# A change to a kernel

A Trainium2 kernel in raw Bass for eight cores. Each change is traced through the code before it is run; then its result is given, and at the end why.

## The inputs

From the reference program:

~~~python
D_MODEL = 2048
BATCH = 4
SEQ = 4096
DEPTH = 2
N_MIXERS = 2
N_MLA_LAYERS = (DEPTH + 1) // 2
N_CONV_LAYERS = DEPTH // 2
MLA_HEADS = 16
QK_NOPE_DIM = 128
QK_ROPE_DIM = 64
V_HEAD_DIM = 128
Q_LORA_RANK = 512
KV_LORA_RANK = 512
MLA_LATENT_DIM = Q_LORA_RANK + KV_LORA_RANK + QK_ROPE_DIM
ROPE_THETA = 10000.0
CONV_WIDTH = 3
D_FF = 4 * D_MODEL
Q_BLOCK = 128
NORM_EPS = 1e-6
N_MOD = 6
kernel_name = "hybrid_mla_shortconv_adaln_sandwich"
def setup_inputs(seed: int = 0) -> dict:
    key = jax.random.key(seed)
    ks = jax.random.split(key, 20)
    f32 = jnp.float32
    def nrm(k, shape, fan_in, mult=1.0):
        return jax.random.normal(k, shape, f32) * (mult * fan_in ** -0.5)
    x = jax.random.normal(ks[0], (BATCH, SEQ, D_MODEL), f32)
    c = jax.random.normal(ks[1], (BATCH, D_MODEL), f32)
    offsets = jax.random.randint(ks[2], (BATCH, 1), 0, 1024, dtype=jnp.int32)
    positions = jnp.arange(SEQ, dtype=jnp.int32)[None, :] + offsets
    w_mod = nrm(ks[3], (DEPTH, D_MODEL, N_MOD * D_MODEL), D_MODEL, 0.5)
    b_mod = 0.02 * jax.random.normal(ks[4], (DEPTH, N_MOD * D_MODEL), f32)
    norm_g = 1.0 + 0.05 * jax.random.normal(ks[5], (DEPTH, 4, D_MODEL), f32)
    mla_w_in = nrm(ks[6], (N_MLA_LAYERS, D_MODEL, MLA_LATENT_DIM), D_MODEL)
    mla_g_q = 1.0 + 0.05 * jax.random.normal(ks[7], (N_MLA_LAYERS, Q_LORA_RANK), f32)
    mla_g_kv = 1.0 + 0.05 * jax.random.normal(ks[8], (N_MLA_LAYERS, KV_LORA_RANK), f32)
    mla_w_uq = nrm(ks[9], (N_MLA_LAYERS, Q_LORA_RANK, MLA_HEADS, QK_NOPE_DIM + QK_ROPE_DIM), Q_LORA_RANK)
    mla_w_ukv = nrm(ks[10], (N_MLA_LAYERS, KV_LORA_RANK, MLA_HEADS, QK_NOPE_DIM + V_HEAD_DIM), KV_LORA_RANK)
    mla_w_o = nrm(ks[11], (N_MLA_LAYERS, MLA_HEADS * V_HEAD_DIM, D_MODEL), MLA_HEADS * V_HEAD_DIM)
    conv_w_in = nrm(ks[12], (N_CONV_LAYERS, D_MODEL, 3 * D_MODEL), D_MODEL)
    conv_w = nrm(ks[13], (N_CONV_LAYERS, CONV_WIDTH, D_MODEL), CONV_WIDTH)
    conv_w_out = nrm(ks[14], (N_CONV_LAYERS, D_MODEL, D_MODEL), D_MODEL)
    mlp_w_up = nrm(ks[15], (DEPTH, D_MODEL, D_FF), D_MODEL)
    mlp_w_down = nrm(ks[16], (DEPTH, D_FF, D_MODEL), D_FF)
    return {"x": x, "c": c, "positions": positions, "w_mod": w_mod, "b_mod": b_mod,
            "norm_g": norm_g, "mla_w_in": mla_w_in, "mla_g_q": mla_g_q, "mla_g_kv": mla_g_kv,
            "mla_w_uq": mla_w_uq, "mla_w_ukv": mla_w_ukv, "mla_w_o": mla_w_o,
            "conv_w_in": conv_w_in, "conv_w": conv_w, "conv_w_out": conv_w_out,
            "mlp_w_up": mlp_w_up, "mlp_w_down": mlp_w_down}
~~~

## The kernel

This version passes the check below. Parts that the changes do not touch are left out, as marked.

~~~python
import math
from contextlib import ExitStack
import numpy as np
import concourse.bass as bass
import concourse.mybir as mybir
from concourse.bass_utils import run_bass_kernel_spmd
F32 = mybir.dt.float32
BF16 = mybir.dt.bfloat16
I32 = mybir.dt.int32
AF = mybir.ActivationFunctionType
ALU = mybir.AluOpType
D = 2048
SEQ = 4096
NH = 16
EPS = 1e-6
SCALE = (128 + 64) ** -0.5
NEG = -30000.0
TW = 1028
ENGS = ("pe", "act", "dve", "pool", "sp")
DMA_POOL = 16
SEM_ROT = 30000
N_ROT = 3
class Buf:
    __slots__ = ("name", "w", "r", "dead")
    def __init__(self, name=""):
        self.name = name
        self.w = None
        self.r = []
        self.dead = False
class Op:
    __slots__ = ("eng", "fn", "deps", "dma", "sem", "val", "signal", "prev")
    def __init__(self, eng, fn, dma):
        self.eng = eng
        self.fn = fn
        self.deps = []
        self.dma = dma
        self.sem = None
        self.val = 0
        self.signal = dma
        self.prev = None
class Ctx:
    def __init__(self, nc, stack):
        self.nc = nc
        self.cnt_sems = {e: [stack.enter_context(nc.semaphore(f"c_{e}_{i}")) for i in range(N_ROT)]
                         for e in ("pe", "act", "dve", "pool")}
        self.cnt = {e: 0 for e in ENGS}
        self.dma_sems = {e: [stack.enter_context(nc.semaphore(f"d_{e}_{i}")) for i in range(DMA_POOL)]
                         for e in ("sp", "pool", "act")}
        self.dma_i = {e: 0 for e in ENGS}
        self.dma_last = {e: {} for e in ENGS}
class Prog:
    def __init__(self, ctx):
        self.ctx = ctx
        self.q = {e: [] for e in ENGS}
    def op(self, eng, name, reads, writes, *a, dma=False, **kw):
        o = Op(eng, (name, a, kw), dma)
        deps = []
# ... lines 58 to 83 left out
        return o
    def dma(self, eng, out, in_, reads=(), writes=(), **kw):
        return self.op(eng, "dma_start", reads, writes, dma=True, out=out, in_=in_, **kw)
    def mm(self, out, lhsT, rhs, start, stop, reads, writes, **kw):
        return self.op("pe", "matmul", reads, writes, out, lhsT=lhsT, rhs=rhs, start=start, stop=stop, **kw)
    def act(self, out, in_, func, reads, writes, **kw):
        return self.op("act", "activation", reads, writes, out=out, in_=in_, func=func, **kw)
    def acopy(self, out, in_, reads, writes):
        return self.op("act", "copy", reads, writes, out=out, in_=in_)
    def vcopy(self, out, in_, reads, writes):
        return self.op("dve", "tensor_copy", reads, writes, out=out, in_=in_)
    def tt(self, out, in0, in1, op, reads, writes, eng="dve"):
        return self.op(eng, "tensor_tensor", reads, writes, out=out, in0=in0, in1=in1, op=op)
    def ts(self, out, in0, s1, op0, reads, writes, s2=None, op1=None):
        kw = {} if op1 is None else {"op1": op1}
        return self.op("dve", "tensor_scalar", reads, writes, out=out, in0=in0, scalar1=s1, scalar2=s2, op0=op0, **kw)
    def stt(self, out, in0, s, in1, op0, op1, reads, writes):
        return self.op("dve", "scalar_tensor_tensor", reads, writes, out=out, in0=in0, scalar=s, in1=in1,
                       op0=op0, op1=op1)
# ... lines 103 to 123 left out
            def wait(sem, val):
                k = id(sem)
                if waited.get(k, 0) >= val:
                    return
                waited[k] = val
                eng.wait_ge(sem, val)
# ... lines 130 to 163 left out
class Tile:
    def __init__(self, handle, bufs):
        self.h = handle
        self.b = bufs
    def __getitem__(self, k):
        return self.h[k]
class Mem:
    def __init__(self, nc):
        self.nc = nc
        self.live = []
        self.n = 0
    def new(self, name, off, shape, dt, nb=1):
        size = (4 if dt in (F32, I32) else 2)
        for s in shape[1:]:
            size *= s
        assert off >= 16512 and off + size <= 229344 and off % 4 == 0, (name, off, size)
        assert size % nb == 0
        part = size // nb
        bufs = []
        gone = []
        for i in range(nb):
            lo, hi = off + i * part, off + (i + 1) * part
            b = Buf(f"{name}.{i}")
            seen = {}
            for ent in self.live:
                if ent[0] < hi and lo < ent[1]:
                    old = ent[2]
                    for o in ([old.w] if old.w is not None else []) + old.r:
                        seen[id(o)] = o
                    gone.append(ent)
            last = {}
            for o in seen.values():
                if o.dma:
                    b.r.append(o)
                else:
                    last.setdefault(o.eng, []).append(o)
            for os in last.values():
                b.r.extend(os)
            bufs.append(b)
        end = off + size
        for ent in gone:
            ent[2].dead = True
        left = []
        for lo, hi, b in self.live:
            if lo < end and off < hi:
                if lo < off:
                    left.append((lo, off, b))
                if hi > end:
                    left.append((end, hi, b))
            else:
                left.append((lo, hi, b))
        self.live = left
        for i, b in enumerate(bufs):
            self.live.append((off + i * part, off + (i + 1) * part, b))
        self.n += 1
        h = self.nc.alloc_sbuf_tensor_at(f"{name}_{self.n}", list(shape), dt, offset=off)
        return Tile(h, bufs)
    def split(self, tile, n):
        old, = tile.b
        lo, hi = [ent[:2] for ent in self.live if ent[2] is old][0]
        self.live = [ent for ent in self.live if ent[2] is not old]
        tile.b = [Buf(f"{old.name}/{k}") for k in range(n)]
        for b in tile.b:
            b.r = list(old.r)
            self.live.append((lo, hi, b))
def view(ap, dims):
    return bass.AP(ap.tensor, ap.offset, [list(ap.ap[0])] + [list(d) for d in dims])
def build(stop_after=99):
    nc = bass.Bass("TRN2", target_bir_lowering=False)
    def din(name, shape, dt=F32):
        return nc.dram_tensor(name, list(shape), dt, kind="ExternalInput")
# ... lines 235 to 256 left out
    out = nc.dram_tensor("out", [2, 16, 128, 2, 512], F32, kind="ExternalOutput")
    xrA = nc.dram_tensor("xrA", [2, 16, 128, TW], F32, kind="Internal")
    xrB = nc.dram_tensor("xrB", [2, 16, 128, TW], F32, kind="Internal")
    xrC = nc.dram_tensor("xrC", [2, 16, 128, 1024], F32, kind="Internal")
    yd = nc.dram_tensor("yd", [16, 128, TW], F32, kind="Internal")
    wob = nc.dram_tensor("wob", [16, 128, 16, 128], BF16, kind="Internal")
    oTd = nc.dram_tensor("oTd", [16, 128, 2, 512], BF16, kind="Internal")
    with ExitStack() as top:
        ctx = Ctx(nc, top)
        ps = top.enter_context(nc.psum_tensor("ps", [128, 8, 512], F32))
        PB = [Buf(f"ps{i}") for i in range(8)]
        P = Prog(ctx)
        M = Mem(nc)
        c0 = [16512]
        def const(name, shape, dt, nb=1):
            size = (4 if dt in (F32, I32) else 2)
            for s in shape[1:]:
                size *= s
            t = M.new(name, c0[0], shape, dt, nb)
            c0[0] += (size + 31) // 32 * 32
            assert c0[0] <= 22656
            return t
# ... lines 279 to 283 left out
        onesD = const("onesD", [128, 128], F32)
# ... lines 285 to 290 left out
        vec = const("vec", [128, 12, 16], F32, 12)
# ... lines 292 to 300 left out
        KB, HF, INVF, SHF = (cst[:, k:k + 1] for k in range(4))
# ... lines 302 to 311 left out
        def mod_load(i, v, kc, slot):
            P.dma("pool", slot[:], w_mod.ap()[i, kc * 128:(kc + 1) * 128, v * D:(v + 1) * D], writes=slot.b)
        def mod_mm(kc, slot, bank):
            for j in range(16):
                P.mm(ps[:, bank, 2 * j:2 * j + 2], slot[:, j * 128:(j + 1) * 128], chl[:, kc, :], kc == 0 and j == 0,
                     kc == 15, slot.b + chl.b, [PB[bank]], skip_group_check=True)
# ... lines 318 to 371 left out
        for kc in range(16):
# ... lines 373 to 376 left out
        for kc in range(16):
# ... lines 378 to 383 left out
        def prep_steps(b):
# ... lines 385 to 389 left out
            X = xh[b % 2]
            def load(kp):
                src = (xo if own else xp).ap()[s, :, 2 * kp:2 * kp + 2, :]
                t = xpc[kp % 4]
                P.dma("sp", t[:, :, 0:w], src, writes=t.b)
# ... lines 395 to 412 left out
            P.tt(accx[:, 0, 0:w], accx[:, 0, 0:w], accx[:, 1, 0:w], ALU.add, accx.b, accx.b)
        def drain(g):
            for _ in g:
                pass
        def step(g):
            next(g, None)
        p67 = [PB[6], PB[7]]
        def rms(dst, src_ps, rd, wr):
            P.act(dst, src_ps, AF.Ln, rd + eps.b, wr, bias=eps[:])
            P.act(dst, dst, AF.Exp, wr, wr, scale=-0.5)
        def xsum(b):
            w2 = 257 if b % 2 == 0 else 256
            for hf in range(2):
                P.mm(ps[:, 6 + hf, 0:w2], onesD[:], accx[:, 0, hf * w2:(hf + 1) * w2], True, True,
                     accx.b + onesD.b, [PB[6 + hf]])
            t = rst[b % 2]
            rms(t[:, 0:2 * w2].rearrange("p (a n) -> p a n", a=2), ps[:, 6:8, 0:w2], p67, t.b)
        bank = [0]
        def unit_kv(b, m):
            p = bank[0]
            bank[0] = (p + 1) % 6
            o = 2 if b % 2 == 0 else 0
            X = xh[b % 2]
            for kc in range(16):
                P.mm(ps[:, p, :], w_in[:, kc, m * 128:(m + 1) * 128], X[:, kc, o:o + 512], kc == 0, kc == 15,
                     [w_in.b[kc // 4], X.b[kc]], [PB[p]])
            return p, rst[b % 2][:, o:o + 512]
        def unit_q(b, m):
            p = bank[0] = (bank[0] + 1) // 2 * 2 % 6
            bank[0] = (p + 2) % 6
            X = xh[b % 2]
            for kc in range(16):
                for hf in range(2):
                    P.mm(ps[:, p + hf, 0:257], w_in[:, kc, m * 128:(m + 1) * 128], X[:, kc, 257 * hf:257 * hf + 257],
                         kc == 0, kc == 15, [w_in.b[kc // 4], X.b[kc]], [PB[p + hf]])
            return p
        def lat_sq(j, v, vb, m, n):
            q = accl if j == 0 else sql[j % 2]
            P.act(q[:, 0:n], v, AF.Square, [vb] + blat.b, q.b, bias=blat[:, m:m + 1])
            P.act(v, v, AF.Identity, [vb] + bglat.b + glat.b, [vb], scale=glat[:, m:m + 1], bias=bglat[:, m:m + 1])
            if j > 0:
                P.tt(accl[:, 0:n], accl[:, 0:n], q[:, 0:n], ALU.add, accl.b + q.b, accl.b)
        def bias_lat():
            P.vcopy(bhl[:, 0, :], vec[:, 0, :], [vec.b[0]], bhl.b)
            P.tt(tmp16[:], vec[:, 0, :], bhl[:, 0, :], ALU.subtract, [vec.b[0]] + bhl.b, tmp16.b)
            P.vcopy(bhl[:, 1, :], tmp16[:], tmp16.b, bhl.b)
            for m in range(9):
                for kc in range(16):
                    P.mm(ps[:, 6, 2 * m:2 * m + 2], w_in[:, kc, m * 128:(m + 1) * 128],
                         bhl[:, :, kc], kc == 0, kc == 15, [w_in.b[kc // 4]] + bhl.b, [PB[6]])
            P.vcopy(blat[:], ps[:, 6, 0:18:2], [PB[6]], blat.b)
            P.tt(blat[:], blat[:], ps[:, 6, 1:18:2], ALU.add, [PB[6]] + blat.b, blat.b)
            P.tt(bglat[:], blat[:], glat[:], ALU.mult, blat.b + glat.b, bglat.b)
        drain(prep_steps(0))
        for kc in range(16):
# ... lines 468 to 470 left out
        def kv_chain(b):
            s = b // 2
            blk = 2 * s + (b % 2)
            def sums():
                P.mm(ps[:, 6, :], onesL[:], accl[:, 0:512], True, True, accl.b + onesL.b, [PB[6]])
                r = r2[rcount[0] % 2]
                rcount[0] += 1
                rms(r[:, 0:512], ps[:, 6, :], [PB[6]], r.b)
                for j in range(4):
                    P.tt(c_kvT[:, j, blk * 512:(blk + 1) * 512], vkv[:, j, :], r[:, 0:512], ALU.mult,
                         [vkv.b[j]] + r.b, [c_kvT.b[blk]])
            def rope():
                P.mm(ps[:, 7, :], fold[:], vr[:], True, True, fold.b + vr.b, [PB[7]])
                P.acopy(krT[:, blk * 512:(blk + 1) * 512], ps[:, 7, :], [PB[7]], [krT.b[blk]])
            return sums, rope
        def q_chain(b):
            s = b // 2
            def sums():
                for hf in range(2):
                    P.mm(ps[:, 6 + hf, 0:257], onesL[:], accl[:, 257 * hf:257 * hf + 257], True, True,
                         accl.b + onesL.b, [PB[6 + hf]])
                r = r2[rcount[0] % 2]
                rcount[0] += 1
                rms(r[:, 0:514].rearrange("p (a n) -> p a n", a=2), ps[:, 6:8, 0:257], p67, r.b)
                for j in range(4):
                    P.tt(cqT[:, j, s, :], vq[:, j, :], r[:, 0:514], ALU.mult, [vq.b[j]] + r.b, [cqT.b[j]])
            return sums
        def late_bias():
            nonlocal c_kvT, cqT, krT, sql, r2
            for kc in range(16):
                mod_mm(kc, mring[kc], 7)
            mod_vec(0, 0, 7)
            bias_lat()
            sql = [M.new("sql", 215840 + 2080 * k, [128, 516], F32) for k in range(2)]
            r2 = [M.new("r2", 222080 + 2080 * k, [128, 516], F32) for k in range(2)]
            c_kvT = M.new("c_kvT", 22656, [128, 4, SEQ], BF16)
            M.split(c_kvT, 8)
            cqT = M.new("cqT", 55424, [128, 4, 4, 514], BF16, 4)
            krT = M.new("krT", 71936, [128, SEQ], BF16, 8)
        def mms(b, u):
            return unit_kv(b, u) if u < 5 else (unit_q(b, u), None)
        def evac(b, u, p, rs):
            rb = rst[b % 2].b
            if u < 4:
                P.tt(vkv[:, u, :], ps[:, p, :], rs, ALU.mult, [PB[p]] + rb, [vkv.b[u]])
            elif u == 4:
                P.tt(vr[:], ps[:, p, :], rs, ALU.mult, [PB[p]] + rb, vr.b)
            else:
                P.tt(vq[:, u - 5, :].rearrange("p (a n) -> p a n", a=2), ps[:, p:p + 2, 0:257],
                     rst[b % 2][:, 0:514].rearrange("p (a n) -> p a n", a=2), ALU.mult,
                     [PB[p], PB[p + 1]] + rb, [vq.b[u - 5]])
        def lat(b, u):
            s = b // 2
            if u < 4:
                lat_sq(u, vkv[:, u, :], vkv.b[u], u, 512)
            elif u == 4:
                cs, cb = (CSq[:, s, 2:514], CSq.b[s]) if b % 2 == 0 else (CSo[:, s, :], CSo.b[s])
                P.stt(vr[:], vr[:], blat[:, 4:5], cs, ALU.add, ALU.mult, vr.b + blat.b + [cb], vr.b)
            else:
                lat_sq(u - 5, vq[:, u - 5, :], vq.b[u - 5], u, 514)
# ... lines 531 to 592 left out
        def load_wat(h):
            if wat[h % 2] is None:
                wat[h % 2] = M.new("wat", 211712 + 4096 * (h % 2), [128, 4, 512], BF16)
            t = wat[h % 2]
            P.dma("pool", t[:], wat_d.ap()[h], writes=t.b)
        fb = [0]
        def proj_atoms(h):
            k = h % 2
            W = wat[k]
# ... lines 602 to 652 left out
        PT = [M.new("PT", 219904 + 1024 * k, [128, 512], BF16) for k in range(4)]
# ... lines 654 to 659 left out
        def mod_atoms():
            for n, (i, v, kc) in enumerate(mjobs):
                while mpos[0] < min(len(mjobs), n + 8):
                    m = mpos[0]
                    mod_load(*mjobs[m], mr[m % 8])
                    mpos[0] += 1
                mod_mm(kc, mr[n % 8], 3)
                if kc == 15:
                    mod_vec(i, v, 3)
                yield
        mg = mod_atoms()
        ocount = [0]
        def o_evac(h, s, hf):
            i = ocount[0] % 2
            L, R, O = lst[i], lrc[i], osb[i]
            bk, c = 4 + hf, slice(2 * hf, 2 * hf + 2)
            o = ps[:, bk, 0:258].rearrange("p (t c) -> p t c", t=2)
            P.ts(L[:, c], o[:, :, 128], 1e-30, ALU.max, [PB[bk]], L.b)
            P.op("dve", "reciprocal", L.b, R.b, out=R[:, c], in_=L[:, c])
            P.tt(O[:, c, :], o[:, :, 0:128], view(R[:, c], [[1, 2], [0, 128]]), ALU.mult, [PB[bk]] + R.b, [O.b[hf]])
        def o_out(h, s, i):
            O = osb[i]
            b = 6 + fb[0] % 2
            fb[0] += 1
            for t in range(4):
                P.mm(ps[:, b, 128 * t:128 * t + 128], O[:, t, :], identb[:], True, True, [O.b[t // 2]] + identb.b, [PB[b]])
            if s < 2:
                P.acopy(oTg0[:, h, 514 * s + 2:514 * s + 514], ps[:, b, :], [PB[b]], [oTg0.b[h]])
            else:
                P.acopy(oTs[i][:], ps[:, b, :], [PB[b]], oTs[i].b)
                P.dma("act", oTd.ap()[h, :, s - 2, :], oTs[i][:], reads=oTs[i].b, writes=[BoTd[h]])
        hchunks = [c for c in range(32) if c // 4 != 6]
        def halo_atoms(h):
# ... lines 693 to 706 left out
            for i, c in enumerate(hchunks):
                P.mm(ps[:, b, 0:8], V[:, c, 0:128], ph[:, 8 * i:8 * i + 8], i == 0, i == 27, [V.b[c // 4]] + ph.b,
                     [PB[b]], skip_group_check=True)
                P.mm(ps[:, b, 8:16], oneb[:], ph[:, 8 * i:8 * i + 8], False, i == 27, oneb.b + ph.b,
                     [PB[b]], skip_group_check=True)
            P.ts(rc[:], ps[:, b, 8:16], 1e-30, ALU.max, [PB[b]], rc.b)
            P.op("dve", "reciprocal", rc.b, rc.b, out=rc[:], in_=rc[:])
            P.tt(oTh[:, h, :], ps[:, b, 0:8], rc[:], ALU.mult, [PB[b]] + rc.b, [oTh.b[h]])
            if h == NH - 1:
                for s in range(2):
# ... lines 717 to 719 left out
        for h in range(NH):
            for s in range(4):
                lst_ = [(8 * j + c, "f") for j in range(s) for c in range(8)]
                lst_ += [(8 * s + 4 + c, "o") for c in range(4)]
                lst_ += [(8 * s + c, c) for c in range(4)]
                for n_, (c, kind) in enumerate(lst_):
                    chunks.append((h, s, c, kind, n_ == 0))
        NCH = len(chunks)
        perh = NCH // NH
        def emit_S(n):
# ... lines 730 to 733 left out
            pt = PT[n % 4]
            j = kind if kind not in ("f", "o") else 0
            w = 512 - 128 * j
            own = kind not in ("f", "o")
            P.mm(ps[:, sb, 0:w], K[:, c * 128:(c + 1) * 128], qn[:, s, 2 + 128 * j:514], True, False,
                 [K.b[c // 4], qn.b[s]], [PB[sb]], skip_group_check=own)
            P.mm(ps[:, sb, 0:w], krT[:, c * 128:(c + 1) * 128], q2[:, s, 2 + 128 * j:514], False, True,
                 [krT.b[c // 4], q2.b[s]], [PB[sb]], skip_group_check=own)
            if own:
                P.mm(ps[:, sb, 0:128], identb[:], trib[:], False, True, identb.b + trib.b, [PB[sb]],
                     skip_group_check=True)
            bias = KB if kind == "o" else 0.0
            P.act(pt[:, 0:w], ps[:, sb, 0:w], AF.Exp, [PB[sb]] + (cst.b if kind == "o" else []), pt.b,
                  scale=SCALE, bias=bias)
        def emit_PV(n):
            h, s, c, kind, first = chunks[n]
            V = Vt[h % 2]
            pt = PT[n % 4]
            j = kind if kind not in ("f", "o") else 0
            for t in range(j, 4):
                bk, oc = 4 + t // 2, 129 * (t % 2)
                P.mm(ps[:, bk, oc:oc + 129], pt[:, 128 * (t - j):128 * (t - j) + 128], V[:, c, :],
                     first and t in (0, 2), t == kind, pt.b + [V.b[c // 4]], [PB[bk]], skip_group_check=True)
        emit_S(0)
        emit_S(1)
# ... lines 759 to 761 left out
        NATOM = 27
        for n in range(NCH):
            h, s, c, kind, first = chunks[n]
            nn = n % perh
            if nn == 40:
                P.dma("pool", wob.ap()[h], wo_d.ap()[h], writes=[Bwob[h]])
            if nn == 0:
                pgen = proj_atoms(h + 1) if h + 1 < NH else iter(())
# ... lines 770 to 773 left out
            if nn == perh - 2:
                drain(pgen)
            if n + 2 < NCH:
                emit_S(n + 2)
# ... lines 778 to 786 left out
            md += 160.5 / NCH
            if md >= 1.0 and not first:
                step(mg)
                md -= 1.0
            since = 0 if first else since + 1
            if pend is not None and since == 2:
                o_out(*pend)
                pend = None
# ... lines 795 to 801 left out
        o_out(*pend)
        drain(mg)
        units = [wob.ap()[dm] for dm in range(16)] * 2
        def mlp_units(l):
            u = []
            for q in range(4):
                u += [wup_d.ap()[l, q * 16 + f] for f in range(16)]
                u += [wdn_d.ap()[l, q, dm] for dm in range(16)]
            return u * 2
        conv_units = [wci_d.ap()[m, s_] for m in range(16) for s_ in (1, 2, 0)] + [wco_d.ap()[dm] for dm in range(16)]
        units += mlp_units(0) + conv_units * 2 + mlp_units(1)
        ring = [None] * 8
        NU = len(units)
        ui = [0, 0]
        def wload():
            i = ui[0]
            if i >= NU:
                return
            ui[0] += 1
            k = (i + 5) % 8
            if ring[k] is None:
                ring[k] = M.new("wr", 154240 + 4096 * k, [128, 16, 128], BF16)
            P.dma("pool", ring[k][:], units[i], reads=[Bwob[i % 16]] if i < 32 else [], writes=ring[k].b)
        def next_w():
            i = ui[1]
            ui[1] += 1
            while ui[0] < min(NU, i + 8):
                wload()
            return ring[(i + 5) % 8]
        T = [M.new("T", 187008 + 4128 * k, [128, TW], F32) for k in range(10)]
        rl, sq, sqd, a1, a2, xr_, hx = T[0:2], T[2], T[3], T[4:6], T[6], T[7:9], T[9]
        Y = [None]
        def newY(w):
            Y[0] = M.new("Y", 22656, [128, 16, w], F32, 16)
        A_OFF, B_OFF = 88448, 121344
        nset = [0]
        def mm_unit(W, rhs, rbufs, w):
            nb, nw = (4, 257) if w == TW else (2, 512)
            nsets = 8 // nb
            s0 = nb * (nset[0] % nsets)
            nset[0] += 1
            for kc in range(16):
                for j in range(nb):
                    P.mm(ps[:, s0 + j, 0:nw], W[:, kc, :], rhs(kc, j, nw), kc == 0, kc == 15, W.b + [rbufs[kc]],
                         [PB[s0 + j]])
            return ps[:, s0:s0 + nb, 0:nw], [PB[s0 + j] for j in range(nb)]
        def flat(ap, w):
            n = 4 if w == TW else 2
            return ap.rearrange("p (a n) -> p a n", a=n)
        def ysum(acc, w):
            nb, nw = (4, 257) if w == TW else (2, 512)
            s0 = nb * (nset[0] % (8 // nb))
            nset[0] += 1
            for j in range(nb):
                P.mm(ps[:, s0 + j, 0:nw], onesD[:], acc[:, j * nw:(j + 1) * nw], True, True, acc.b + onesD.b,
                     [PB[s0 + j]])
            rms(flat(acc[:, 0:w], w), ps[:, s0:s0 + nb, 0:nw], [PB[s0 + j] for j in range(nb)], acc.b)
        def sq_add(acc, dm, src, sbufs, scratch, w, eng="dve"):
            if dm == 0:
                P.act(acc[:, 0:w], src, AF.Square, sbufs, acc.b)
                return lambda: None
            P.act(scratch[:, 0:w], src, AF.Square, sbufs, scratch.b)
            return lambda: P.tt(acc[:, 0:w], acc[:, 0:w], scratch[:, 0:w], ALU.add, acc.b + scratch.b, acc.b, eng=eng)
        def post(g, gate, rstd, w, xsrc, xbufs, xdst, dbufs, from_yd=None, wx=None, need2=True):
            def load(dm):
                t = xr_[dm % 2]
                if wx is None:
                    P.dma("sp", t[:, 0:w], xsrc(dm), reads=xbufs(dm), writes=t.b)
                else:
                    P.dma("sp", t[:, 0:w].rearrange("p (a n) -> p a n", a=2), xsrc(dm), reads=xbufs(dm), writes=t.b)
            def yload(dm):
                t = hx
                P.dma("sp", t[:, 0:w], yd.ap()[dm, :, 0:w], reads=[from_yd[dm]], writes=t.b)
            load(0)
            if from_yd is not None:
                yload(0)
            prev = None
            for dm in range(16):
                if dm + 1 < 16:
                    load(dm + 1)
                x = xr_[dm % 2]
                if from_yd is None:
                    y, yb = Y[0][:, dm, 0:w], [Y[0].b[dm]]
                else:
                    y, yb = hx[:, 0:w], hx.b
                if prev is not None:
                    add = sq_add(a2, dm - 1, prev[0], prev[1], sq, w)
                P.stt(y, y, vec[:, gate, dm:dm + 1], rstd[:, 0:w], ALU.mult, ALU.mult, yb + [vec.b[gate]] + rstd.b, yb)
                if from_yd is None:
                    P.tt(y, y, x[:, 0:w], ALU.add, yb + x.b, yb)
                    src, sb_ = y, yb
                else:
                    P.tt(x[:, 0:w], y, x[:, 0:w], ALU.add, yb + x.b, x.b)
                    src, sb_ = x[:, 0:w], x.b
                    if dm + 1 < 16:
                        yload(dm + 1)
                if need2:
                    P.dma("sp", xdst(dm), src, reads=sb_, writes=dbufs(dm))
                else:
                    P.dma("sp", xdst(dm), src.rearrange("p (a n) -> p a n", a=2), reads=sb_)
                if need2:
                    if prev is not None:
                        add()
                    prev = (src, sb_)
                    if from_yd is not None:
                        add = sq_add(a2, dm, src, sb_, sq, w)
                        add()
                        prev = None
                yield
            if need2:
                if prev is not None:
                    sq_add(a2, 15, prev[0], prev[1], sq, w)()
                yield
                ysum(a2, w)
        def hpass(dst, av, bv, w, src=None, sbufs=None, tmp=None):
            def load(kc):
                t = xr_[kc % 2]
                P.dma("sp", t[:, 0:w], src(kc), reads=sbufs(kc), writes=t.b)
            if src is not None:
                load(0)
            for kc in range(16):
                if src is not None:
                    if kc + 1 < 16:
                        load(kc + 1)
# ... lines 926 to 928 left out
                t = tmp[kc % len(tmp)]
                P.stt(t[:, 0:w], x, vec[:, av, kc:kc + 1], a2[:, 0:w], ALU.mult, ALU.mult, xb + [vec.b[av]] + a2.b, t.b)
                P.act(dst[:, kc, 0:w], t[:, 0:w], AF.Identity, t.b + [vec.b[bv]], [dst.b[kc]], bias=vec[:, bv, kc:kc + 1])
                yield
        def mk_rhs(t, w):
            return lambda kc, j, nw: t[:, kc, j * nw:(j + 1) * nw]
        def dbl(name):
            return [[Buf(f"{name}{g}_{dm}") for dm in range(16)] for g in range(2)]
        BxA, BxB, BxC = dbl("xA"), dbl("xB"), dbl("xC")
        Byd = [Buf(f"yd{dm}") for dm in range(16)]
        def x_in(g):
            return lambda dm: xo.ap()[2 * g:2 * g + 2, :, dm, :].rearrange("s p t -> p s t")
        def piece(d, g):
            return lambda dm: d.ap()[g, dm]
        def bufs(bb, g):
            return lambda dm: [bb[g][dm]]
        newY(TW)
        bg = iter(())
# ... lines 947 to 949 left out
        for g in range(2):
            if g == 1:
                oT = oTg1
                hT = M.new("hT", B_OFF, [128, 16, TW], BF16, 16)
                def o_bg():
                    yield from post(0, 2, a1[0], TW, x_in(0), lambda dm: [], piece(xrA, 0), bufs(BxA, 0), wx=2)
                    yield from hpass(hT, 4, 3, TW, tmp=[hx, sq])
                bg = o_bg()
            for dm in range(16):
                W = next_w()
                if g == 0 and dm == 0:
                    oTg1 = M.new("oTg1", A_OFF, [128, 16, TW], BF16, 16)
                    for h in range(16):
                        P.dma("sp", oTg1[:, h, :].rearrange("p (s n) -> p s n", s=2)[:, :, 2:514], oTd.ap()[h],
                              reads=[BoTd[h]], writes=[oTg1.b[h]])
                    for s in range(2):
                        P.vcopy(oTg1[:, :, 514 * s:514 * s + 2], oTh[:, :, 4 + 2 * s:6 + 2 * s], oTh.b, oTg1.b)
                o, ob = mm_unit(W, mk_rhs(oT, TW), oT.b, TW)
                if g == 0:
                    P.acopy(flat(Y[0][:, dm, :], TW), o, ob, [Y[0].b[dm]])
                    sq_add(a1[0], dm, Y[0][:, dm, :], [Y[0].b[dm]], sqd, TW)()
                else:
                    t = rl[dm % 2]
                    P.acopy(flat(t[:], TW), o, ob, t.b)
                    P.dma("sp", yd.ap()[dm], t[:], reads=t.b, writes=[Byd[dm]])
                    sq_add(a1[1], dm, t[:], t.b, sqd, TW, "pool")()
                step(bg)
            ysum(a1[g], TW)
        drain(bg)
        def mlp(l, w, hT, bgs, nxt_h, slow):
            for g in range(2):
                bg = bgs[g]
                tick = [0]
                def bstep(pace=2 if slow and g == 0 else 1):
                    tick[0] += 1
                    if tick[0] % pace == 0:
                        step(bg)
                hbg = iter(())
                for q in range(4):
                    aT = M.new("aT", A_OFF, [128, 16, w], BF16, 16)
                    for f in range(16):
                        W = next_w()
                        o, ob = mm_unit(W, mk_rhs(hT, w), hT.b, w)
                        t = rl[f % 2]
                        P.act(flat(t[:, 0:w], w), o, AF.Relu, ob, t.b)
                        P.act(aT[:, f, :], t[:, 0:w], AF.Square, t.b, [aT.b[f]])
                        bstep()
                    if q == 0:
                        if not (slow and g == 0):
                            drain(bg)
                        newY(w)
                    if q == 1:
                        drain(bg)
                    for dm in range(16):
                        W = next_w()
                        if q == 3 and dm == 0 and nxt_h[g] is not None:
                            hT2 = M.new("hT", B_OFF, [128, 16, TW if nxt_h[g][1] == TW else 1024], BF16, 16)
                            hbg = nxt_h[g][0](hT2)
                        o, ob = mm_unit(W, mk_rhs(aT, w), aT.b, w)
                        y, yb = Y[0][:, dm, :], [Y[0].b[dm]]
                        if q < 2:
                            bstep()
                        if q == 0:
                            P.acopy(flat(y, w), o, ob, yb)
                        else:
                            P.tt(flat(y, w), o, flat(y, w), ALU.add, ob + yb, yb)
                        if q == 3:
                            sq_add(a1[g], dm, y, yb, sqd, w)()
                            step(hbg)
                drain(hbg)
                ysum(a1[g], w)
                if nxt_h[g] is not None:
                    hT = hT2
            return hT
        def hgen(av, bv, w, d, bb, g, wx=False):
            def f(hT2):
                return hpass(hT2, av, bv, w, src=piece(d, g), sbufs=bufs(bb, g), tmp=[rl[1], hx])
            return (f, w)
        hT = mlp(0, TW, hT,
                 [post(1, 2, a1[1], TW, x_in(1), lambda dm: [], piece(xrA, 1), bufs(BxA, 1), from_yd=Byd, wx=2),
                  post(0, 5, a1[0], TW, piece(xrA, 0), bufs(BxA, 0), piece(xrB, 0), bufs(BxB, 0))],
                 [hgen(4, 3, TW, xrA, BxA, 1), hgen(7, 6, TW, xrB, BxB, 0)], True)
        post_in = [post(1, 5, a1[1], TW, piece(xrA, 1), bufs(BxA, 1), piece(xrB, 1), bufs(BxB, 1)), None]
        def own_cols(d, g):
            return lambda dm: d.ap()[g, dm].rearrange("p (s t) -> p s t", s=2)[:, :, 2:514]
        post_in[1] = post(0, 8, a1[0], 1024, own_cols(xrB, 0), bufs(BxB, 0), piece(xrC, 0), bufs(BxC, 0), wx=2)
        for g in range(2):
            bg = post_in[g]
            gT = M.new("gT", A_OFF, [128, 16, 1024], BF16, 16)
            for m in range(16):
                c, z, acc = rl[0], rl[1], sqd
                o, ob = mm_unit(next_w(), mk_rhs(hT, TW), hT.b, TW)
                P.acopy(flat(c[:], TW), o, ob, c.b)
                step(bg)
                o, ob = mm_unit(next_w(), mk_rhs(hT, TW), hT.b, TW)
                P.tt(flat(z[:], TW), o, flat(c[:], TW), ALU.mult, ob + c.b, z.b)
                if g == 0:
                    P.ts(z[:, 0:2], z[:, 0:2], HF, ALU.mult, z.b + cst.b, z.b)
                zv = z[:].rearrange("p (s t) -> p s t", s=2)
                av = acc[:, 0:1024].rearrange("p (s t) -> p s t", s=2)
                P.ts(av, zv[:, :, 2:514], cw[:, m, 2:3], ALU.mult, z.b + cw.b, acc.b)
                P.stt(av, zv[:, :, 1:513], cw[:, m, 1:2], av, ALU.mult, ALU.add, z.b + cw.b + acc.b, acc.b)
                P.stt(av, zv[:, :, 0:512], cw[:, m, 0:1], av, ALU.mult, ALU.add, z.b + cw.b + acc.b, acc.b)
                W = next_w()
                s0 = 4 * (nset[0] % 2)
                nset[0] += 1
                for kc in range(16):
                    for j in range(2):
                        P.mm(ps[:, s0 + j, :], W[:, kc, :], hT[:, kc, 514 * j + 2:514 * j + 514], kc == 0, kc == 15,
                             W.b + [hT.b[kc]], [PB[s0 + j]])
                P.tt(gT[:, m, :].rearrange("p (s t) -> p s t", s=2), ps[:, s0:s0 + 2, :], av, ALU.mult,
                     [PB[s0], PB[s0 + 1]] + acc.b, [gT.b[m]])
            drain(bg)
            newY(1024)
            if g == 0:
                hT2 = M.new("hT", B_OFF, [128, 16, TW], BF16, 16)
                hbg = hpass(hT2, 7, 6, TW, src=piece(xrB, 1), sbufs=bufs(BxB, 1), tmp=[rl[1], hx])
            else:
                hT2 = M.new("hT", B_OFF, [128, 16, 1024], BF16, 16)
                hbg = hpass(hT2, 10, 9, 1024, src=piece(xrC, 0), sbufs=bufs(BxC, 0), tmp=[rl[1], hx])
            nset[0] = 0
            for dm in range(16):
                W = next_w()
                o, ob = mm_unit(W, mk_rhs(gT, 1024), gT.b, 1024)
                y, yb = Y[0][:, dm, :], [Y[0].b[dm]]
                P.acopy(flat(y, 1024), o, ob, yb)
                sq_add(a1[g], dm, y, yb, sqd, 1024)()
                step(hbg)
            drain(hbg)
            ysum(a1[g], 1024)
            nset[0] = 0
            hT = hT2
        def out_piece(g):
            return lambda dm: out.ap()[g, dm]
        mlp(1, 1024, hT,
            [post(1, 8, a1[1], 1024, own_cols(xrB, 1), bufs(BxB, 1), piece(xrC, 1), bufs(BxC, 1), wx=2),
             post(0, 11, a1[0], 1024, piece(xrC, 0), bufs(BxC, 0), out_piece(0), None, need2=False)],
            [hgen(10, 9, 1024, xrC, BxC, 1), None], False)
        drain(post(1, 11, a1[1], 1024, piece(xrC, 1), bufs(BxC, 1), out_piece(1), None, need2=False))
        P.emit()
    return nc
def make_in_maps(x, c, positions, w_mod, b_mod, norm_g, mla_w_in, mla_g_q, mla_g_kv, mla_w_uq, mla_w_ukv,
                 mla_w_o, conv_w_in, conv_w, conv_w_out, mlp_w_up, mlp_w_down):
    f32 = np.float32
    con = np.ascontiguousarray
    x = np.asarray(x, f32)
    c = np.asarray(c, f32)
    positions = np.asarray(positions, np.int32)
    invf = (10000.0 ** (-np.arange(0, 64, 2, dtype=np.float64) / 64) / (2 * np.pi)).astype(f32)
    shf = np.concatenate([np.full(64, 0.25), np.full(32, 0.5), np.zeros(32)]).astype(f32)
    kk = np.arange(128)[:, None]
    qq = np.arange(128)[None, :]
    w_in = np.asarray(mla_w_in, f32)[0]
    rope = w_in[:, 1024:1088]
    w_in = np.concatenate([w_in[:, 512:1024], rope, rope[:, 32:], rope[:, :32], w_in[:, :512]], axis=1)
    wq = np.asarray(mla_w_uq, f32)[0].transpose(1, 0, 2)
    wkv = np.asarray(mla_w_ukv, f32)[0].transpose(1, 0, 2)
    wat = np.concatenate([wkv, wq, wq[:, :, 160:192], wq[:, :, 128:160]], axis=2)
    gq = np.asarray(mla_g_q, f32)[0].reshape(4, 128).T
    gkv = np.asarray(mla_g_kv, f32)[0].reshape(4, 128).T
    def sq(w):
        return con(np.asarray(w, f32)[0].reshape(16, 128, 16, 128).transpose(2, 1, 0, 3))
# ... lines 1112 to 1128 left out
    for core in range(8):
# ... lines 1130 to 1146 left out
        cst[:, 2] = np.tile(invf, 4)
        cst[:, 3] = shf
        hm = np.zeros((128, 28, 8), f32)
        for i, ch in enumerate(k for k in range(32) if k // 4 != 6):
            j, oth = ch // 8, ch % 8 >= 4
            for s in range(4):
                if s < j or (s == j and (not oth or not half)):
                    hm[:, i, 2 * s:2 * s + 2] = NEG
                if ch % 8 == 7 and s == (j if half else j + 1):
                    hm[127, i, 2 * s] = NEG
        hm = hm.reshape(128, 224)
        maps.append(dict(shared, xo=xo, xp=xp, poso=poso, posp=posp, cst=cst, hm=hm,
                         cvec=con(c[b].reshape(16, 128).T)))
    return maps
def kernel(**inputs):
    maps = make_in_maps(**inputs)
    nc = build()
    res = run_bass_kernel_spmd(nc, maps, core_ids=list(range(8)))
    out = np.empty((4, SEQ, D), np.float32)
    for core in range(8):
        b, half = core // 2, core % 2
        r = np.asarray(res.results[core]["out"], np.float32).reshape(2, D, 2, 512)
        for s in range(4):
            a = (2 * s + half) * 512
            out[b, a:a + 512] = r[s // 2, :, s % 2, :].T
    return out
~~~

## The check

Each version is built for the chip and then run in the instruction-level simulator with its race detector on. The run must end, and the outputs must be finite and agree with the reference within bounds. A version can fail by a data race, a semaphore race, a deadlock, NaN or inf, wrong values, a read of memory that it has not written, or a refusal by the build. The simulator fills memory that was never written with NaN and refuses most reads of bytes that still belong to an earlier tile. The race detector takes semaphore waits and drains, with what follows from them, as order. Queue order serves between TensorE's matmuls and transposes, except in the row-tile case below; on another engine it does not order a compute instruction's write after an earlier compute instruction's read, whatever the distance. It also counts as data races, when nothing orders them, two engines on one PSUM bank and 32-partition quadrant, reads included; two matmuls from different row tiles of one tiling mode into one bank and quadrant; and two Pool instructions in which different Q7 cores both read or both write the same 16 partitions, the cores being counted from each operand's start partition. A wait on an engine's compute instruction covers its earlier compute instructions. Most reads of SBUF or PSUM bytes last written under another tensor's name are refused, padding included.

## Change 1, to the kernel above

~~~diff
--- before.py
+++ after.py
@@ -848,9 +848,14 @@
         def flat(ap, w):
             n = 4 if w == TW else 2
             return ap.rearrange("p (a n) -> p a n", a=n)
-        def ysum(acc, w):
+        held = []
+        def let_go():
+            for f in held:
+                f()
+            held.clear()
+        def ysum(acc, w, wide=False):
             nb, nw = (4, 257) if w == TW else (2, 512)
-            s0 = nb * (nset[0] % (8 // nb))
+            s0 = nb * (nset[0] % (8 // nb)) if not wide else 4 * (nset[0] % 2)
             nset[0] += 1
             for j in range(nb):
                 P.mm(ps[:, s0 + j, 0:nw], onesD[:], acc[:, j * nw:(j + 1) * nw], True, True, acc.b + onesD.b,
@@ -973,9 +978,85 @@
                     P.acopy(flat(t[:], TW), o, ob, t.b)
                     P.dma("sp", yd.ap()[dm], t[:], reads=t.b, writes=[Byd[dm]])
                     sq_add(a1[1], dm, t[:], t.b, sqd, TW, "pool")()
+                let_go()
                 step(bg)
-            ysum(a1[g], TW)
+            held.append(lambda g=g: ysum(a1[g], TW))
         drain(bg)
+        def last_quarter(aT):
+            while ui[0] < NU - 8:
+                wload()
+            W = [ring[(NU - 16 + k + 5) % 8] for k in range(8)]
+            for k in range(8):
+                t = M.new("wx", B_OFF + 4096 * k, [128, 16, 128], BF16)
+                P.dma("pool", t[:], units[NU - 8 + k], writes=t.b)
+                W.append(t)
+            XT = [M.new("xt", o, [128, 16, 256], F32, 4) for o in (187008, 187008 + 6 * 4128)]
+            S = [M.new("ls", 187008 + 4 * 4128 + 2048 * k, [128, 512], F32) for k in range(2)]
+            A0 = M.new("la", 187008 + 5 * 4128, [128, 512], F32)
+            A23 = [M.new("la", 187008 + 5 * 4128 + 2048 + 1024 * k, [128, 256], F32) for k in range(2)]
+            Yt = Y[0]
+            YB = []
+            for dm in range(16):
+                row = [Buf(f"Yt{dm}_{k}") for k in range(4)]
+                for b in row:
+                    b.w, b.r = Yt.b[dm].w, list(Yt.b[dm].r)
+                YB.append(row)
+            def xload(lot):
+                t = XT[lot % 2]
+                for i in range(4):
+                    P.dma("sp", t[:, 4 * i:4 * i + 4, :],
+                          xrC.ap()[1, 4 * i:4 * i + 4, :, 256 * lot:256 * lot + 256].rearrange("d p t -> p d t"),
+                          reads=BxC[1][4 * i:4 * i + 4], writes=[t.b[i]])
+            def sums(A, n):
+                bk = nset[0] % 8
+                nset[0] += 1
+                P.mm(ps[:, bk, 0:n], onesD[:], A[:, 0:n], True, True, A.b + onesD.b, [PB[bk]])
+                rms(A[:, 0:n], ps[:, bk, 0:n], [PB[bk]], A.b)
+            def fin(lot, dm, A, a0, eng):
+                t0 = 256 * lot
+                y, yb = Yt[:, dm, t0:t0 + 256], [YB[dm][lot]]
+                P.stt(y, y, vec[:, 11, dm:dm + 1], A[:, a0:a0 + 256], ALU.mult, ALU.mult, yb + [vec.b[11]] + A.b, yb)
+                xt = XT[lot % 2]
+                P.tt(y, y, xt[:, dm, :], ALU.add, yb + [xt.b[dm // 4]], yb, eng=eng)
+                if dm % 2 == 1:
+                    P.dma("sp", out.ap()[1, dm - 1:dm + 1, :, lot // 2, t0 % 512:t0 % 512 + 256].rearrange("d p t -> p d t"),
+                          Yt[:, dm - 1:dm + 1, t0:t0 + 256], reads=[YB[dm - 1][lot], YB[dm][lot]])
+            xload(0)
+            xload(1)
+            for p, (t0, n, A) in enumerate([(0, 512, A0), (512, 256, A23[0]), (768, 256, A23[1])]):
+                lots = range(t0 // 256, (t0 + n) // 256)
+                for dm in range(16):
+                    bk = nset[0] % 8
+                    nset[0] += 1
+                    for kc in range(16):
+                        P.mm(ps[:, bk, 0:n], W[dm][:, kc, :], aT[:, kc, t0:t0 + n], kc == 0, kc == 15,
+                             W[dm].b + [aT.b[kc]], [PB[bk]])
+                    y, yb = Yt[:, dm, t0:t0 + n], [YB[dm][k] for k in lots]
+                    P.tt(y, ps[:, bk, 0:n], y, ALU.add, [PB[bk]] + yb, yb)
+                    if dm == 0:
+                        P.act(A[:, 0:n], y, AF.Square, yb, A.b)
+                    else:
+                        q = S[dm % 2]
+                        P.act(q[:, 0:n], y, AF.Square, yb, q.b)
+                        P.tt(A[:, 0:n], A[:, 0:n], q[:, 0:n], ALU.add, A.b + q.b, A.b,
+                             eng="pool" if p == 1 and dm < 12 else "dve")
+                    if dm == 1 and p > 0:
+                        if p == 1:
+                            sums(A0, 512)
+                        else:
+                            sums(A23[0], 256)
+                            xload(2)
+                            xload(3)
+                    if p > 0 and dm >= 2:
+                        for e in range(16 * (dm - 2) // 14, 16 * (dm - 1) // 14):
+                            if p == 1:
+                                fin(0, e, A0, 0, "dve")
+                                fin(1, e, A0, 256, "pool")
+                            else:
+                                fin(2, e, A23[0], 0, "pool" if e % 2 else "dve")
+            sums(A23[1], 256)
+            for e in range(16):
+                fin(3, e, A23[1], 0, "pool" if e % 2 else "dve")
         def mlp(l, w, hT, bgs, nxt_h, slow):
             for g in range(2):
                 bg = bgs[g]
@@ -993,6 +1074,7 @@
                         t = rl[f % 2]
                         P.act(flat(t[:, 0:w], w), o, AF.Relu, ob, t.b)
                         P.act(aT[:, f, :], t[:, 0:w], AF.Square, t.b, [aT.b[f]])
+                        let_go()
                         bstep()
                     if q == 0:
                         if not (slow and g == 0):
@@ -1000,6 +1082,9 @@
                         newY(w)
                     if q == 1:
                         drain(bg)
+                    if q == 3 and nxt_h[g] is None:
+                        last_quarter(aT)
+                        return None
                     for dm in range(16):
                         W = next_w()
                         if q == 3 and dm == 0 and nxt_h[g] is not None:
@@ -1017,7 +1102,7 @@
                             sq_add(a1[g], dm, y, yb, sqd, w)()
                             step(hbg)
                 drain(hbg)
-                ysum(a1[g], w)
+                held.append(lambda g=g: ysum(a1[g], w))
                 if nxt_h[g] is not None:
                     hT = hT2
             return hT
@@ -1040,6 +1125,7 @@
                 c, z, acc = rl[0], rl[1], sqd
                 o, ob = mm_unit(next_w(), mk_rhs(hT, TW), hT.b, TW)
                 P.acopy(flat(c[:], TW), o, ob, c.b)
+                let_go()
                 step(bg)
                 o, ob = mm_unit(next_w(), mk_rhs(hT, TW), hT.b, TW)
                 P.tt(flat(z[:], TW), o, flat(c[:], TW), ALU.mult, ob + c.b, z.b)
@@ -1076,7 +1162,7 @@
                 sq_add(a1[g], dm, y, yb, sqd, 1024)()
                 step(hbg)
             drain(hbg)
-            ysum(a1[g], 1024)
+            held.append(lambda g=g: ysum(a1[g], 1024, g == 0))
             nset[0] = 0
             hT = hT2
         def out_piece(g):
@@ -1085,7 +1171,6 @@
             [post(1, 8, a1[1], 1024, own_cols(xrB, 1), bufs(BxB, 1), piece(xrC, 1), bufs(BxC, 1), wx=2),
              post(0, 11, a1[0], 1024, piece(xrC, 0), bufs(BxC, 0), out_piece(0), None, need2=False)],
             [hgen(10, 9, 1024, xrC, BxC, 1), None], False)
-        drain(post(1, 11, a1[1], 1024, piece(xrC, 1), bufs(BxC, 1), out_piece(1), None, need2=False))
         P.emit()
     return nc
 def make_in_maps(x, c, positions, w_mod, b_mod, norm_g, mla_w_in, mla_g_q, mla_g_kv, mla_w_uq, mla_w_ukv,
~~~

### Trace

1. Hunks in order.
- `ysum` gains `wide` (`s0 = 4 * (nset[0] % 2)`); `held` and `let_go()` defer calls.
- O-projection: `let_go()` before `step(bg)`; `ysum(a1[g], TW)` is held.
- `last_quarter`: tiles `wx` (B_OFF), `XT`, `S`, `A0`, `A23` (over `T`), Bufs `YB`, banks `nset[0] % 8`, stores to `out[1]`.
- `mlp`: `let_go()` before `bstep()`; early return at q=3 when `nxt_h[g] is None`; `ysum` held.
- Conv: `let_go()` after the first `acopy`; `ysum(a1[g], 1024, g == 0)` held.
- The final `drain(post(1, 11, ...))` is removed.
The body of `Prog.op` and `emit` are left out.

2. Does a held `ysum` come after its reader? `post(0, 2, a1[0])` first steps at g=1, dm=0, where `let_go()` stands just above `step(bg)`. After `drain(bg)`, `ysum(a1[1])` runs in `mlp` at q=0, f=0, before the `bstep()` that starts `post(1, 2, a1[1])`. The same order holds at mlp g=1 and conv m=0. The next `sq_add` into `a1[g]` is a full group later. `g` is bound by `g=g`; `w` is fixed per `mlp` call. Each rstd exists before its first read.

3. Banks with the shift. `mm_unit` readers are recorded straight after their matmuls, before `let_go()`, so `PB` tracks every reuse. Conv g=1, m=0: `nset[0] = 0`; the first unit takes banks 0-3 (nset 1). The held `ysum` is wide: s0 = 4, banks 4-5. The next unit gets `4 * (2 % 2)` = 0, and its writes name `PB[0..3]`, read by the earlier `acopy`. In `mlp(1)`: unit banks 0-1, `ysum` banks 2-3. No output is pending across either call.

4. Weight counters. NU = 32 + 256 + 128 + 256 = 672. On entry `ui[1]` = 656; the last `next_w` (i=655) loaded while `ui[0] < 663`, so `ui[0]` = 663. The loop runs once, loading unit 663 into slot 668 % 8 = 4, last holding unit 655, whose matmuls are already recorded. `W[k]` = `ring[(661 + k) % 8]`: unit 656 sits in slot 5, unit 663 in slot 4. Units 664-671 go to `wx`. These sixteen are `wdn_d[1, 3, dm]` in order.

5. Does `wx` overwrite live data? It spans 121344 to 154112, below the ring at 154240. That is the 32768-byte `hT`, last read by the q=3 up matmuls; `M.new` copies those readers into `b.r`. `aT` occupies 88448 to 121216 and is untouched.

6. Placement over `T`. `XT[0]`: 187008 to 203392. `S[0]`, `S[1]`: 203520 to 207616. `A0`: 207648 to 209696. `A23`: 209696 to 211744. `XT[1]`: 211776 to 228160, under 229344. All are disjoint and 4-aligned. `post(0, 11)` was drained at q=1, `hbg` is empty, and `held` was emptied at q=0, f=0, so no old `T` Buf is used again. Each new tile is written under its own name first: `XT` by `xload`, `S` and the accumulators by `Square`.

7. `YB` inherits `b.w` and `b.r` from `Yt.b[dm]`, the q=2 add. `Yt` stays the same tensor, so no name conflict arises. Pass 0 names lots 0 and 1 for columns 0:512, pass 1 lot 2, pass 2 lot 3; these match `t0 // 256`.

8. The `fin` schedule. For dm=2: `range(0, 1)`; dm=8: `range(96 // 14, 112 // 14)` = `range(6, 8)`; dm=15: `range(14, 16)`. The ranges are contiguous and cover 0-15. `sums(A0, 512)` comes at p=1, dm=1, before the first `fin` at dm=2; all adds into `A0` were recorded in pass 0. `sums(A23[0])` comes at p=2, dm=1 likewise. The store at odd `dm` names both `YB[dm - 1][lot]` and `YB[dm][lot]`.

9. Is `XT` reloaded too early? `xload(2)` writes `XT[0]` and `xload(3)` writes `XT[1]` at p=2, dm=1. All lot 0 and lot 1 `fin` calls were recorded in pass 1 with `xt.b[dm // 4]` as a read. Buf i covers `4 * i:4 * i + 4`, 4096 bytes, equal to 16384 / 4. The reload carries those readers as dependencies. `xrC[1]` is written by `post(1, 8)` under `BxC[1]`, which `xload` names.

10. Values. `A0` column j is token j of lots 0-1, with `a0` = 0 and 256. Output index `lot // 2`, `t0 % 512`: lot 2 gives (1, 0:256), lot 3 (1, 256:512), matching the removed `"p (a n) -> p a n", a=2`. The formula `y * gate * rstd + x` with gate 11 equals that of `post`. Both DMAs are `p d t` with 1 KiB contiguous rows and the SBUF partition in dim 0. Shapes [128,4,256] and [128,2,256] agree on both sides.

11. Engine legality. The Pool instructions are `tt` on `A`, `q`, `y`, `xt`, all SBUF; the Trainium skill, "PSUM — Partial Sum Buffer", bars GpSimd from PSUM, and `P.tt(y, ps[...], y, ...)` stays on DVE with one PSUM input. `stt` is DVE only. Matmul outputs are at most 512 fp32, one bank, with `kc == 0` starting each group.

12. Pool neighbours. In pass 1 the Pool queue alternates `A23[0]` adds with `fin(1, e)` adds. Every operand starts at partition 0 over 128 partitions, so core k touches only its own 16 partitions and the cross-core rule is not met. Successive adds into `A23[0]` list `A.b` as read and write. At dm=12 the chain moves to DVE through the same Buf. `S[dm % 2]` is rewritten by ACT with `q.b` as a write after the Pool read recorded on `q.b`. The handling of several readers per Buf lies in the left-out `op`.

13. Bank sharing. Each unit's bank is read once by the DVE add; `sums` takes its own bank, read by ACT in `rms`. Reuse eight steps later names the same `PB[bk]`. No two engines read one bank without a tracked write between.

14. Can anything wait for ever? Every dependency points to an earlier recorded op. The nine Pool DMAs wait on up matmuls that need nothing later from Pool. The `xload(2)` DMAs on SP wait on pass 1 `fin` adds, recorded earlier. The DMAs of the removed drain were only tracked loads and `out` stores without write Bufs; the new 32 stores have the same form, and their final wait belongs to `emit`, which is left out. Added counts are small: 768 matmuls replace 512.

15. Weighing. No printed line yields a fault. The riskiest new access is the reload of `XT[0]` and `XT[1]` while Pool and DVE may still read lots 0 and 1; it is closed by `yb + [xt.b[dm // 4]]` in `fin` together with `writes=[t.b[i]]` in `xload`. Next comes the `wx` load over `hT`, closed by the reader transfer in `M.new`. The remaining risk is a race through reader bookkeeping in the unseen `op`. The forecast is a pass.

Verdict before the run: it passes the check (chance of passing: 80 in 100).

### Result

The version passed the check. It also gave the right result on a Trainium2 chip.

## Why change 1 passed

A near version read memory that it had not written, or went out of bounds:

~~~text
RuntimeError: Attempt to read data for sbuf tensor Y_166_210 (id: 173) accessed memory that's potentially conflicting with
  - Y_147_191 (line 219, 
~~~

From that version to this one:

~~~diff
--- before.py
+++ after.py
@@ -995,10 +995,10 @@
             A0 = M.new("la", 187008 + 5 * 4128, [128, 512], F32)
             A23 = [M.new("la", 187008 + 5 * 4128 + 2048 + 1024 * k, [128, 256], F32) for k in range(2)]
-            Yt = M.new("Y", 22656, [128, 16, 1024], F32, 16)
+            Yt = Y[0]
             YB = []
             for dm in range(16):
                 row = [Buf(f"Yt{dm}_{k}") for k in range(4)]
                 for b in row:
-                    b.r = list(Yt.b[dm].r)
+                    b.w, b.r = Yt.b[dm].w, list(Yt.b[dm].r)
                 YB.append(row)
             def xload(lot):
~~~

The weak point is how `last_quarter` takes hold of the running sum. Its first access to it is a read: `P.tt(y, ps[:, bk, 0:n], y, ALU.add, [PB[bk]] + yb, yb)` adds the q=3 product onto what q=0 to 2 left at offset 22656. Those bytes were last written under the tensor made by `newY(w)` at q=0. `Yt = Y[0]` keeps that tensor, so reader and writer share a name, and `b.w, b.r = Yt.b[dm].w, list(Yt.b[dm].r)` passes the q=2 add and its readers to the four lot Bufs.

The deciding rule is the check's own, echoed in the message: most reads of bytes last written under another tensor's name are refused. The near version wrote `Yt = M.new("Y", 22656, [128, 16, 1024], F32, 16)`, a second tensor over the same bytes, read before anything is written under it. The message names `Y_166_210` being read against `Y_147_191`: likely the new tile and the `newY` tile, first met at the add for p=0, dm=0.

The refusal concerns names only. `Mem.new` copies `old.w` and `old.r` into the new `b.r`, and the add lists `yb` as a write, so order likely survived there; no chip result is given for that version.

The trace in hindsight. One detail is false: step 6 has `post(0, 11)` drained at q=1, but `mlp(1, ...)` is called with `slow` False, so `if not (slow and g == 0):` drains it at q=0; the conclusion of that step stands. Step 7 decided it: "`Yt` stays the same tensor, so no name conflict arises", with the inherited `b.w` and `b.r`; this is the line the near version lacks. Step 15 ranked the `XT` reload and the `wx` load as the riskiest accesses and omitted the `Yt` read. Steps 5, 9 and 12 rested on the left-out body of `op` for several readers per Buf, step 14 on the left-out `emit` for the final wait on the `out` stores. The pass with the race detector on settles the bookkeeping doubt; the right result on the chip supports it for that run.

To carry over. When a change re-splits the dependency tracking of an SBUF accumulator that is read before it is rewritten, check that it keeps the tensor handle that wrote the bytes and hands the last writer and readers to the new tracking objects. A fresh allocation at the same offset is a new name, and the check refuses such an accumulator's first read if it comes before anything is written under that name.
